# A change to a kernel

A Trainium2 kernel in raw Bass. Each change is traced through the code before it is run; then its result is given, and at the end why.

## The reference

~~~python
import math
import jax, jax.numpy as jnp
from jax import lax
import numpy as np
D_MODEL = 1024
BATCH = 1
SEQ = 512
DEPTH = 2
N_MIXERS = 2
N_ATTN_LAYERS = (DEPTH + 1) // 2
N_POOL_LAYERS = DEPTH // 2
N_HEADS = 8
HEAD_DIM = D_MODEL // N_HEADS // 2
V_DIM = 2 * HEAD_DIM
ATTN_SCALE = HEAD_DIM ** -0.5
Q_BLOCK = 128
POOL_WINDOWS = (2, 4, 8, 16)
N_POOL_GROUPS = len(POOL_WINDOWS)
POOL_GROUP_DIM = D_MODEL // N_POOL_GROUPS
D_FF = 2816
CONV_WIDTH = 3
PLE_DIM = 256
RMS_EPS = 1e-6
kernel_name = "hybrid_diffattn_multipool_convglu_ple"
def rmsnorm(x, g):
    xf = x.astype(jnp.float32)
    inv = lax.rsqrt(jnp.mean(xf * xf, axis=-1, keepdims=True) + RMS_EPS)
    return (xf * inv).astype(x.dtype) * g
def lambda_init_fn(layer_idx):
    return 0.8 - 0.6 * math.exp(-0.3 * layer_idx)
def diff_attention(xn, w_qkv, lam_q1, lam_k1, lam_q2, lam_k2, sub_g, w_o, lambda_init):
    B, S, _ = xn.shape
    qkv = xn @ w_qkv
    q, k, v = jnp.split(qkv, 3, axis=-1)
    q = q.reshape(B, S, N_HEADS, 2, HEAD_DIM).transpose(0, 2, 3, 1, 4)
    k = k.reshape(B, S, N_HEADS, 2, HEAD_DIM).transpose(0, 2, 3, 1, 4)
    v = v.reshape(B, S, N_HEADS, V_DIM).transpose(0, 2, 1, 3)
    lam = (jnp.exp(jnp.sum(lam_q1.astype(jnp.float32) * lam_k1.astype(jnp.float32)))
           - jnp.exp(jnp.sum(lam_q2.astype(jnp.float32) * lam_k2.astype(jnp.float32)))
           + lambda_init)
    n_blocks = S // Q_BLOCK
    q_blocks = q.reshape(B, N_HEADS, 2, n_blocks, Q_BLOCK, HEAD_DIM).transpose(3, 0, 1, 2, 4, 5)
    k_pos = jnp.arange(S)
    def one_block(args):
        q_blk, blk_idx = args
        s = jnp.einsum('bhcqd,bhckd->bhcqk', q_blk, k).astype(jnp.float32) * ATTN_SCALE
        q_pos = blk_idx * Q_BLOCK + jnp.arange(Q_BLOCK)
        causal = k_pos[None, :] <= q_pos[:, None]
        s = jnp.where(causal, s, -jnp.inf)
        a = jax.nn.softmax(s, axis=-1)
        w = (a[:, :, 0] - lam * a[:, :, 1]).astype(v.dtype)
        return jnp.einsum('bhqk,bhkv->bhqv', w, v)
    o = lax.map(one_block, (q_blocks, jnp.arange(n_blocks)))
    o = o.transpose(1, 0, 3, 2, 4).reshape(B, S, N_HEADS, V_DIM)
    o = rmsnorm(o, sub_g) * (1.0 - lambda_init)
    return o.reshape(B, S, N_HEADS * V_DIM) @ w_o
def multiscale_pool(xn, w_pool, b_pool, scale):
    B, S, D = xn.shape
    xf = xn.astype(jnp.float32)
    cs = jnp.cumsum(xf, axis=1)
    count_base = jnp.arange(1, S + 1, dtype=jnp.float32)[None, :, None]
    outs = []
    for g, win in enumerate(POOL_WINDOWS):
        sl = slice(g * POOL_GROUP_DIM, (g + 1) * POOL_GROUP_DIM)
        cs_g = cs[..., sl]
        lag = jnp.pad(cs_g, ((0, 0), (win, 0), (0, 0)))[:, :S]
        mean = (cs_g - lag) / jnp.minimum(count_base, float(win))
        outs.append(mean - xf[..., sl])
    y = jnp.stack(outs, axis=2).astype(xn.dtype)
    y = jnp.einsum('bsgc,gce->bsge', y, w_pool) + b_pool
    return y.reshape(B, S, D) * scale
def conv_glu_ffn(xn, w_up, conv_w, conv_b, w_down):
    u = xn @ w_up
    u = lax.conv_general_dilated(
        u, conv_w[:, None, :].astype(u.dtype), window_strides=(1,),
        padding=((CONV_WIDTH - 1, 0),),
        dimension_numbers=('NWC', 'WIO', 'NWC'),
        feature_group_count=2 * D_FF) + conv_b
    gate, up = jnp.split(u, 2, axis=-1)
    return (jax.nn.silu(gate) * up) @ w_down
def setup_inputs(seed: int = 0) -> dict:
    key = jax.random.key(seed)
    ks = jax.random.split(key, 24)
    f32 = jnp.float32
    def nrm(k, shape, scale):
        return jax.random.normal(k, shape, f32) * scale
    def gain(k, shape):
        return 1.0 + 0.05 * jax.random.normal(k, shape, f32)
    return {
        "x": nrm(ks[0], (BATCH, SEQ, D_MODEL), 1.0),
        "p": nrm(ks[1], (DEPTH, BATCH, SEQ, PLE_DIM), 1.0),
        "mix_norm_g": gain(ks[2], (DEPTH, D_MODEL)),
        "w_qkv": nrm(ks[3], (N_ATTN_LAYERS, D_MODEL, 3 * D_MODEL), D_MODEL ** -0.5),
        "lam_q1": nrm(ks[4], (N_ATTN_LAYERS, HEAD_DIM), 0.1),
        "lam_k1": nrm(ks[5], (N_ATTN_LAYERS, HEAD_DIM), 0.1),
        "lam_q2": nrm(ks[6], (N_ATTN_LAYERS, HEAD_DIM), 0.1),
        "lam_k2": nrm(ks[7], (N_ATTN_LAYERS, HEAD_DIM), 0.1),
        "attn_sub_g": gain(ks[8], (N_ATTN_LAYERS, V_DIM)),
        "w_attn_out": nrm(ks[9], (N_ATTN_LAYERS, N_HEADS * V_DIM, D_MODEL), (N_HEADS * V_DIM) ** -0.5),
        "w_pool": nrm(ks[10], (N_POOL_LAYERS, N_POOL_GROUPS, POOL_GROUP_DIM, POOL_GROUP_DIM), POOL_GROUP_DIM ** -0.5),
        "b_pool": nrm(ks[11], (N_POOL_LAYERS, N_POOL_GROUPS, POOL_GROUP_DIM), 0.02),
        "pool_scale": 0.5 + 0.05 * jax.random.normal(ks[12], (N_POOL_LAYERS, D_MODEL), f32),
        "ffn_norm_g": gain(ks[13], (DEPTH, D_MODEL)),
        "w_up": nrm(ks[14], (DEPTH, D_MODEL, 2 * D_FF), D_MODEL ** -0.5),
        "conv_w": nrm(ks[15], (DEPTH, CONV_WIDTH, 2 * D_FF), CONV_WIDTH ** -0.5),
        "conv_b": nrm(ks[16], (DEPTH, 2 * D_FF), 0.02),
        "w_down": nrm(ks[17], (DEPTH, D_FF, D_MODEL), D_FF ** -0.5),
        "ple_norm_g": gain(ks[18], (DEPTH, D_MODEL)),
        "w_ple_gate": nrm(ks[19], (DEPTH, D_MODEL, D_MODEL), D_MODEL ** -0.5),
        "w_ple_proj": nrm(ks[20], (DEPTH, PLE_DIM, D_MODEL), PLE_DIM ** -0.5),
        "final_norm_g": gain(ks[21], (D_MODEL,)),
    }
def reference(x, p, mix_norm_g, w_qkv, lam_q1, lam_k1, lam_q2, lam_k2, attn_sub_g, w_attn_out,
              w_pool, b_pool, pool_scale, ffn_norm_g, w_up, conv_w, conv_b, w_down,
              ple_norm_g, w_ple_gate, w_ple_proj, final_norm_g):
    h = x
    attn_idx = 0
    pool_idx = 0
    for i in range(DEPTH):
        hn = rmsnorm(h, mix_norm_g[i])
        if i % N_MIXERS == 0:
            mix = diff_attention(hn, w_qkv[attn_idx], lam_q1[attn_idx], lam_k1[attn_idx],
                                 lam_q2[attn_idx], lam_k2[attn_idx], attn_sub_g[attn_idx],
                                 w_attn_out[attn_idx], lambda_init_fn(i))
            attn_idx += 1
        else:
            mix = multiscale_pool(hn, w_pool[pool_idx], b_pool[pool_idx], pool_scale[pool_idx])
            pool_idx += 1
        h = h + mix
        h = h + conv_glu_ffn(rmsnorm(h, ffn_norm_g[i]), w_up[i], conv_w[i], conv_b[i], w_down[i])
        gate = jax.nn.sigmoid(rmsnorm(h, ple_norm_g[i]) @ w_ple_gate[i])
        h = h + gate * (p[i] @ w_ple_proj[i])
    return rmsnorm(h, final_norm_g)
_drawn_inputs = setup_inputs
def setup_inputs(seed=0):
    import zlib
    import numpy as np
    out = dict(_drawn_inputs(seed))
    spreads = {}
    factors = {'lam_k1': 2.706, 'lam_q2': 2.876, 'b_pool': 8.0, 'conv_b': 3.697, 'ple_norm_g': 6.16}
    for name, (base, spread) in spreads.items():
        noise = np.random.default_rng([zlib.crc32(name.encode()), seed]).standard_normal(out[name].shape)
        drawn = base * np.exp(spread * noise) if base else spread * noise
        out[name] = __import__('jax').numpy.asarray(drawn.astype(out[name].dtype))
    for name, factor in factors.items():
        out[name] = (out[name] * factor).astype(out[name].dtype)
    return out
~~~

## The kernel

This version passes the check below. Parts that the changes do not touch are left out, as marked.

~~~python
import math
from contextlib import ExitStack
import numpy as np
import concourse.bass as bass
from concourse import mybir
F32 = mybir.dt.float32
F32R = mybir.dt.float32r
BF16 = mybir.dt.bfloat16
ALU = mybir.AluOpType
ACT = mybir.ActivationFunctionType
AX_X = mybir.AxisListType.X
P = 128
D_MODEL = 1024
SEQ = 512
DEPTH = 2
# ... lines 16 to 25 left out
KT = D_MODEL // P
# ... lines 27 to 29 left out
POOL_KT = D_MODEL // len(POOL_WINDOWS) // P
GROUP = SEQ // P
N_GROUPS = N_HEADS // GROUP
ROW_HEADS = N_HEADS - 1
FFN_PARTS = (8, 8, 6)
SEVEN_PARTS = (0, 1)
SLOTS = 4
WARM_UP = 8
UNIT_BLOCKS = KT
LOOK = 2
PAD = 2
# ... lines 41 to 49 stand in the diff
        nonlocal n, r, results
        phases[name], raws[name], before[name] = (n, units, blocks), r, results
        n, r, results = n + units, r + (units if loads is None else loads), results + gives
    add("v", N_GROUPS * KT // 2, KT, 0)
    add("kq", 2 * N_HEADS, KT, 0)
    add("wo", KT, KT, KT)
    add("emb0", 2, KT, 0)
    for layer in range(DEPTH):
        if layer:
            add("emb1a", 1, KT, 0)
            add("pool", 2, KT, KT)
            add("emb1b", 1, KT, 0)
# ... lines 62 to 68 stand in the diff
    return phases, raws, before, n, r
PHASES, RAWS_BEFORE, RESULTS_BEFORE, N_UNITS, N_RAWS = plan()
SEVEN = {f"down{layer}{part}" for layer in range(DEPTH) for part in SEVEN_PARTS}
def phase_of(n):
    return next(name for name, (first, units, _) in PHASES.items() if first <= n < first + units)
# ... lines 74 to 77 left out
def raw_of(n):
    name = phase_of(n)
    return RAWS_BEFORE[name] + n - PHASES[name][0]
def raw_slot(r):
    return r % SLOTS
# ... lines 83 to 95 stand in the diff
def hybrid_trunk(nc, gain_and_x0, xT, pT, weights, final_gain, columns, out, o_rows):
    with ExitStack() as ctx:
        def sem(name):
            return ctx.enter_context(nc.semaphore(name))
        def sb(name, shape, dt, scope=ctx):
            return scope.enter_context(nc.sbuf_tensor(name, shape, dt))
# ... lines 102 to 110 left out
        wT_hi = sb("wT_hi", [P, CAUSAL], F32R, product)
        wT_lo = sb("wT_lo", [P, CAUSAL], F32R, product)
        q_hi = sb("q_hi", [P, SEQ], F32R, product)
        q_lo = sb("q_lo", [P, SEQ], F32R, product)
# ... lines 115 to 121 stand in the diff
        product.close()
        product = ExitStack()
        before_last_head = sb("before_last_head", [P, N_HEADS - 1, SEQ], F32, product)
# ... lines 125 to 183 left out
        c32 = sb("c32", [P, 2, SEQ], F32, mlp)
        s32 = sb("s32", [P, SEQ], F32, mlp)
        gt = sb("gt", [P, (SHARES + 1) * HALF], F32, mlp)
# ... lines 187 to 192 left out
        hi_done, lo_done, unit_done, evac_done = sem("hi_done"), sem("lo_done"), sem("unit_done"), sem("evac_done")
# ... lines 194 to 198 left out
        lam_prod, lam_sum, lam_exp, lam_diff, lam_done, subg_done = (
            sem("lam_prod"), sem("lam_sum"), sem("lam_exp"), sem("lam_diff"), sem("lam_done"), sem("subg_done"))
        xhi_done, x_ready, sq_done, acc_done = sem("xhi_done"), sem("x_ready"), sem("sq_done"), sem("acc_done")
        ones_done, parts_done, oparts_done = sem("ones_done"), sem("parts_done"), sem("oparts_done")
        ss_done, rms_done, icol_done, diag_done, spread_done, inv_done = (
            sem("ss_done"), sem("rms_done"), sem("icol_done"), sem("diag_done"), sem("spread_done"), sem("inv_done"))
        v_mm, vhi_done, vlo_done = sem("v_mm"), sem("vhi_done"), sem("vlo_done")
        qhi_done, qlo_done, k32_done, khi_done, klo_done = (
            sem("qhi_done"), sem("qlo_done"), sem("k32_done"), sem("khi_done"), sem("klo_done"))
        scores_done, max_done, neg_done, exp_done = sem("scores_done"), sem("max_done"), sem("neg_done"), sem("exp_done")
        rsum_done, ratio_done, oeps_done, w_done = sem("rsum_done"), sem("ratio_done"), sem("oeps_done"), sem("w_done")
        w_T, wthi_done, wtlo_done = sem("w_T"), sem("wthi_done"), sem("wtlo_done")
        pv_done, o32_done, osq_done, oss_done, ovar_done, orms_done, oicol_done, odiag_done, ospread_done = (
            sem("pv_done"), sem("o32_done"), sem("osq_done"), sem("oss_done"), sem("ovar_done"), sem("orms_done"),
# ... lines 213 to 219 stand in the diff
            sem("gmul_done"), sem("ghi_done"), sem("glo_done"))
        emb_mm, emb_done, arg_done, sig_done, ple_done = (
            sem("emb_mm"), sem("emb_done"), sem("arg_done"), sem("sig_done"), sem("ple_done"))
        bs_done, h_biased = sem("bs_done"), sem("h_biased")
        band_one, band_below, band_set, band_diff, band_done, edge_done = (
            sem("band_one"), sem("band_below"), sem("band_set"), sem("band_diff"), sem("band_done"), sem("edge_done"))
        z_mm, zhi_done, zlo_done, pool_mm = sem("z_mm"), sem("zhi_done"), sem("zlo_done"), sem("pool_mm")
        h_T, h_copied, gate_mm, gate_done, gated_done, h_added = (
            sem("h_T"), sem("h_copied"), sem("gate_mm"), sem("gate_done"), sem("gated_done"), sem("h_added"))
        first_sq, second_sq, piece_sq, last_sq, token_total, token_var, frms_done, finv_done, gain_in, gained_done = (
            sem("first_sq"), sem("second_sq"), sem("piece_sq"), sem("last_sq"), sem("token_total"), sem("token_var"), sem("frms_done"),
            sem("finv_done"), sem("gain_in"), sem("gained_done"))
        y_dve, y_act, out_done = sem("y_dve"), sem("y_act"), sem("out_done")
# ... lines 233 to 266 left out
        first_sum = small[:, 84:88]
# ... lines 268 to 295 left out
        WO_BANKS = (1, 0, 7, 3)
        WT_BANKS = [(0, 512), (512, 384), (896, 384)]
        def combos_before(name, quad):
# ... lines 299 to 305 stand in the diff
        def look_of(part):
            return LOOK + 1 if part in SEVEN_PARTS else LOOK
        half = [slice(0, HEAD_DIM), slice(HEAD_DIM, P)]
        FIRST_KQ = PHASES["kq"][0]
        block = ctx.enter_context(nc.Block())
        @block.sync
        def _(sp):
            def load(r):
                return sp.dma_start(w_raw[raw_slot(r)][:, :], weights[r, :, :])
            for k in range(2):
                half_unit = slice(k * SEQ, (k + 1) * SEQ)
                arrived = raw_in[0] if k else half_in
                sp.dma_start(w_raw[0][:, half_unit], weights[0, :, half_unit]).then_inc(arrived, 16)
                sp.dma_start(h[:, k + 1, :], xT[k]).then_inc(x_in[k + 1], 16)
            for n in range(1, SLOTS):
                load(n).then_inc(raw_in[n], 16)
                for k in range(2 * n + 1, min(2 * n + 3, KT)):
                    sp.dma_start(h[:, k, :], xT[k - 1]).then_inc(x_in[k], 16)
            sp.dma_start(params[:, :, :], columns[:, :, :]).then_inc(par_in, 16)
            sp.dma_start(p_raw[:, :, :], pT.rearrange("j p s -> p j s")).then_inc(p_in, 16)
            for r in range(SLOTS, N_RAWS):
# ... lines 327 to 333 stand in the diff
                src = emb[:, :, :].rearrange("p (x t) c -> p t x c", x=2)[:, t, halves, :]
                dst = out_view[:, t, :].rearrange("p (x c) -> p x c", x=2)[:, halves, :]
                sp.dma_start(dst, src).then_inc(out_done, 16)
            for t in range(TT - 1):
                sp.wait_ge(y_dve, 2 * (t + 1))
                store(t, slice(0, 2))
            sp.wait_ge(y_act, 1)
            store(TT - 1, slice(0, 1))
            sp.wait_ge(out_done, 16 * (TT + 1))
        @block.scalar
        def _(act):
            def split_hi(n, a=0):
                if n >= N_UNITS:
                    return
                if phase_of(n) in SEVEN:
                    return seven_hi(n)
                s, w, r = slot_of(n), blocks_of(n) * P, raw_of(n)
                act.wait_ge(raw_in[raw_slot(r)], landed(r, a))
                if n >= SLOTS:
                    act.wait_ge(unit_done, SLOTS * a + n - SLOTS + 1)
                act.activation(w_hi[s][:, 0:w], w_raw[raw_slot(r)][:, 0:w], ACT.Copy).then_inc(hi_done, 1)
            def seven_hi(n):
# ... lines 356 to 362 stand in the diff
                elif step == "S1":
                    act.wait_ge(s1_done, nth)
                    src = w_sum
                elif step == "S2":
                    act.wait_ge(s2_done, nth)
                    src = w_sum
                elif step == "S3":
                    act.wait_ge(s3_done, nth)
                    src = w_raw[raw_slot(quad_raw(name, quad, "A21"))]
                else:
                    act.wait_ge(s4_done, nth)
                    src = w_sum
                act.wait_ge(unit_done, n - SLOTS + 1)
# ... lines 376 to 463 left out
            def exps(hd):
                for qt in range(TT):
                    w = (qt + 1) * P
                    act.wait_ge(neg_done, 2 * hd + qt // 2 + 1)
                    for c in range(2):
                        at = key_off(qt)
# ... lines 470 to 501 left out
            def loop(name, body):
                bodies = PHASES[name][1] // SLOTS
                with act.Fori(0, bodies - 1) as a:
                    body(a)
                body(bodies - 1)
            def look_hi(name, u, a):
                n = PHASES[name][0] + u + look_of(int(name[-1]))
                if isinstance(a, int):
                    split_hi(n + SLOTS * a)
                else:
                    split_hi(n, a)
# ... lines 513 to 549 left out
            for layer in range(DEPTH):
# ... lines 551 to 581 left out
                for part, tiles in enumerate(FFN_PARTS):
                    name = f"up{layer}{part}"
                    pairs = layer * FT + done
                    def up_body(a):
                        for v in range(2):
                            j = 2 * a + v + done
                            pair = 2 * a + v + pairs
                            for c in range(2):
                                look_hi(name, 2 * v + c, a)
                                last_tap(a, v, c)
                                if c == 0:
                                    act.wait_ge(conv_done, 2 * pair + 1)
                                    act.activation(s32[:, :], c32[:, 0, :], ACT.Silu).then_inc(silu_done, 1)
                            act.wait_ge(gmul_done, pair + 1)
                            act.activation(g_hi[:, 2 * a + v, :], g32[:, :], ACT.Copy).then_inc(ghi_done, 1)
                    def last_tap(a, v, c):
                        j = 2 * a + v + done
                        act.wait_ge(evac_done, SLOTS * a + result_of(name, 2 * v + c))
                        act.activation(c32[:, c, :], u32[:, c, PAD:PAD + SEQ], ACT.Identity,
                                       scale=tap(layer, 2, j + c * FT),
                                       bias=conv_bias(layer, j + c * FT)).then_inc(tap_done, 1)
                    def silu(a, v):
                        pair = 2 * a + v + pairs
                        act.wait_ge(conv_done, 2 * pair + 1)
                        act.activation(s32[:, :], c32[:, 0, :], ACT.Silu).then_inc(silu_done, 1)
# ... lines 607 to 644 stand in the diff
                if layer == DEPTH - 1:
                    break
                name = f"ple{layer}"
                norm = NORM_PLE0
                split_hi(PHASES[name][0] + LOOK)
                rms_of(norm)
                split_hi(PHASES[name][0] + LOOK + 1)
                split_hi(PHASES[name][0] + LOOK + 2)
                inverse(norm)
                for m in range(KT):
                    act.wait_ge(arg_done, KT * layer + m + 1)
                    act.activation(s32[:, :], c32[:, 0, :], ACT.Sigmoid).then_inc(sig_done, 1)
# ... lines 657 to 675 left out
            def table(function):
                at = next(tables)
# ... lines 678 to 790 left out
        def _(dve):
            def split_lo(n, a=0):
                if n >= N_UNITS:
                    return
                if phase_of(n) in SEVEN:
                    return seven_lo(n)
                s, w = slot_of(n), blocks_of(n) * P
                dve.wait_ge(hi_done, SLOTS * a + n + 1)
                dve.tensor_tensor(w_lo[s][:, 0:w], w_raw[raw_slot(raw_of(n))][:, 0:w], w_hi[s][:, 0:w].bitcast(F32),
                                  ALU.subtract).then_inc(lo_done, 1)
            def first_sum(name, quad):
                for block in ("A21", "A22"):
                    r = quad_raw(name, quad, block)
                    dve.wait_ge(raw_in[raw_slot(r)], landed(r))
                a21, a22 = (w_raw[raw_slot(quad_raw(name, quad, b))][:, :] for b in ("A21", "A22"))
                n = PHASES[name][0] + len(STEPS) * quad
                if quad:
                    dve.wait_ge(lo_done, n - 1)
                dve.tensor_tensor(w_sum[:, :], a21, a22, ALU.add).then_inc(s1_done, 1)
            def seven_lo(n):
                name = phase_of(n)
                quad, at = divmod(n - PHASES[name][0], len(STEPS))
                step = STEPS[at]
                a11, a21 = (w_raw[raw_slot(quad_raw(name, quad, b))][:, :] for b in ("A11", "A21"))
                src = {"S1": w_sum[:, :], "S2": w_sum[:, :], "S4": w_sum[:, :], "S3": a21}.get(step)
                if src is None:
                    src = w_raw[raw_slot(quad_raw(name, quad, step))][:, :]
                dve.wait_ge(hi_done, n + 1)
                dve.tensor_tensor(w_lo[slot_of(n)][:, :], src, w_hi[slot_of(n)][:, :].bitcast(F32),
                                  ALU.subtract).then_inc(lo_done, 1)
# ... lines 821 to 828 stand in the diff
                a11, a21 = (w_raw[raw_slot(quad_raw(name, quad, b))][:, :] for b in ("A11", "A21"))
                dve.wait_ge(s1_done, combos_before(name, quad) + 1)
                dve.tensor_tensor(a21, a11, a21, ALU.subtract).then_inc(s3_done, 1)
            def fourth_sum(name, quad):
                dve.wait_ge(s2_done, combos_before(name, quad) + 1)
                dve.wait_ge(lo_done, PHASES[name][0] + len(STEPS) * quad + STEPS.index("S2") + 1)
                a12 = w_raw[raw_slot(quad_raw(name, quad, "A12"))]
                dve.tensor_tensor(w_sum[:, :], a12[:, :], w_sum[:, :], ALU.subtract).then_inc(s4_done, 1)
# ... lines 837 to 845 stand in the diff
                dve.tensor_tensor(dst, bank[BANK_OF[quad][b]][:, :].rearrange("p (m c) -> p m c", m=2), dst,
                                  ALU.add).then_inc(evac_done, 1)
            dve.wait_ge(const_done, 3)
            dve.tensor_copy(ones_r[:, :], ones[:, :]).then_inc(ones_done, 1)
            def x_low(norm, m, g, hi=x_hi, lo=x_lo):
                dve.wait_ge(xhi_done, KT * norm + m + 1)
                dve.scalar_tensor_tensor(out=lo[:, m, :], in0=h[:, m, :], scalar=g, in1=hi[:, m, :].bitcast(F32),
                                         op0=ALU.mult, op1=ALU.subtract).then_inc(x_ready, 1)
# ... lines 854 to 958 left out
            def softmax_first(hd):
                for qt in range(TT):
                    dve.wait_ge(scores_done, 3 * hd + max(qt, 1))
                    at, w = key_off(qt), (qt + 1) * P
# ... lines 963 to 968 left out
            def softmax_second(hd):
                for pair in range(2):
                    tiles = slice(2 * pair, 2 * pair + 2)
# ... lines 972 to 977 left out
                    for qt in (2 * pair, 2 * pair + 1):
                        at, w = key_off(qt), (qt + 1) * P
# ... lines 980 to 998 left out
            def output_inverse(hp):
                nth = hp - ROW_HEADS
# ... lines 1001 to 1076 left out
            def loop(name, body):
                bodies = PHASES[name][1] // SLOTS
                with dve.Fori(0, bodies - 1) as a:
                    body(a)
                body(bodies - 1)
            def look_lo(name, u, a):
                n = PHASES[name][0] + u + look_of(int(name[-1]))
                if isinstance(a, int):
                    split_lo(n + SLOTS * a)
                else:
                    split_lo(n, a)
# ... lines 1088 to 1093 left out
            for layer in range(DEPTH):
# ... lines 1095 to 1131 left out
                for part, tiles in enumerate(FFN_PARTS):
                    name = f"up{layer}{part}"
                    pairs = layer * FT + done
                    def evacuate(a, v, c):
                        n = PHASES[name][0] + 2 * v + c
                        dve.wait_ge(unit_done, SLOTS * a + n + 1)
                        dve.tensor_tensor(u32[:, c, PAD:], bank[2 * v + c][:, :], inv[:, :],
                                          ALU.mult).then_inc(evac_done, 1)
                    def convolve(a, v, c):
                        j = 2 * a + v + done
                        pair = 2 * a + v + pairs
                        dve.wait_ge(tap_done, 2 * pair + c + 1)
                        dve.scalar_tensor_tensor(
                            out=c32[:, c, :], in0=u32[:, c, PAD - 1:PAD - 1 + SEQ],
                            scalar=tap(layer, 1, j + c * FT), in1=c32[:, c, :],
                            op0=ALU.mult, op1=ALU.add).then_inc(conv1_done, 1)
                        dve.wait_ge(conv1_done, 2 * pair + c + 1)
                        dve.scalar_tensor_tensor(
                            out=c32[:, c, :], in0=u32[:, c, PAD - 2:PAD - 2 + SEQ],
                            scalar=tap(layer, 0, j + c * FT), in1=c32[:, c, :],
                            op0=ALU.mult, op1=ALU.add).then_inc(conv_done, 1)
                    def up_body(a):
                        for v in range(2):
                            pair = 2 * a + v + pairs
                            for c in range(2):
                                evacuate(a, v, c)
                                look_lo(name, 2 * v + c, a)
                                convolve(a, v, c)
                            dve.wait_ge(silu_done, pair + 1)
                            dve.wait_ge(conv_done, 2 * pair + 2)
                            dve.tensor_tensor(g32[:, :], s32[:, :], c32[:, 1, :], ALU.mult).then_inc(gmul_done, 1)
# ... lines 1163 to 1208 stand in the diff
                            dve.tensor_tensor(gt[:, 5 * HALF:7 * HALF].rearrange("p (x c) -> p x c", x=2),
                                              gt[:, 4 * HALF:5 * HALF].rearrange("p (o c) -> p o c", o=1).broadcast_to((P, 2, HALF)),
# ... lines 1211 to 1241 stand in the diff
                if layer == DEPTH - 1:
                    break
                name = f"ple{layer}"
                norm = NORM_PLE0
                split_lo(PHASES[name][0] + LOOK)
                inverse(norm)
                if layer == 0:
                    dve.wait_ge(band_set, 2 * G)
                    for mat, width in ((band32, P), (edge32, EDGE)):
                        dve.tensor_tensor(mat[:, :, 0:width], mat[:, :, 0:width],
                                          ident[:, 0:width].rearrange("p (o c) -> p o c", o=1).broadcast_to((P, G, width)),
                                          ALU.subtract).then_inc(band_diff, 1)
# ... lines 1254 to 1337 left out
        def _(pe):
# ... lines 1339 to 1443 left out
            def head_transposes(hp):
                pe.wait_ge(w_done, TT * (hp + 1))
                for kt in range(TT):
                    for qt in range(kt, TT):
                        b = min(kt, 2)
                        at = wt_off(kt) + (qt - kt) * P - WT_BANKS[b][0]
# ... lines 1450 to 1453 left out
            def head_product(hp, dst):
                g, cols = hp // GROUP, slice(hp % GROUP * P, (hp % GROUP + 1) * P)
                for kt in range(TT):
                    pe.wait_ge(wtlo_done, 3 * hp + min(kt, 2) + 1)
                    at, w = wt_off(kt), (TT - kt) * P
# ... lines 1459 to 1465 left out
            def output_spread(hp):
                nth = hp - ROW_HEADS
# ... lines 1468 to 1557 left out
            def embedding(n, layer, m):
# ... lines 1559 to 1570 left out
                exact(bank[4 + m % 3][:, :], parts).then_inc(unit_done if m % TT == TT - 1 else emb_mm, 1)
            def seven_products(name, layer, part, pairs):
# ... lines 1573 to 1575 left out
                def product(quad, at, ks, opens, closes):
                    step = STEPS[at]
                    n = first + len(STEPS) * quad + at
                    w1, w0, at_share = w_hi[slot_of(n)], w_lo[slot_of(n)], slice(SHARE[step] * HALF, (SHARE[step] + 1) * HALF)
                    dst = bank[BANK_OF[quad][INTO[step]]]
# ... lines 1581 to 1587 stand in the diff
                            pe.wait_ge(evac_done, result_of(name, {"A11": 0, "S1": 6, "A12": 5}[step]))
                    for m in range(2):
                        for j in ks:
                            if quad == 0 and m == 0:
                                pe.wait_ge(glo_done, pairs + 2 * j + odd + 1)
                            cols = slice((GROUP * m + j) * P, (GROUP * m + j + 1) * P)
                            out = dst[:, m * HALF:(m + 1) * HALF]
                            begins = step in ("A11", "S1", "A12") and m == 0 and j == 0
# ... lines 1596 to 1619 left out
            for layer in range(DEPTH):
                if layer:
# ... lines 1622 to 1624 left out
                    def pool_product(half, t):
# ... lines 1626 to 1635 left out
                        for g in range(2):
                            tiles = [half * TT + g * POOL_KT + k for k in range(POOL_KT)]
# ... lines 1638 to 1677 left out
                for part, tiles in enumerate(FFN_PARTS):
                    name = f"up{layer}{part}"
                    def up_body(a, first):
# ... lines 1681 to 1762 left out
def layout(x, p, mix_norm_g, w_qkv, lam_q1, lam_k1, lam_q2, lam_k2, attn_sub_g, w_attn_out,
           w_pool, b_pool, pool_scale, ffn_norm_g, w_up, conv_w, conv_b, w_down,
           ple_norm_g, w_ple_gate, w_ple_proj, final_norm_g):
    def unit(rows, width):
        k = rows.shape[0] // P
        block = rows.reshape(k, P, width).transpose(1, 0, 2).reshape(P, k * width)
        return np.pad(block, ((0, 0), (0, UNIT_BLOCKS * P - k * width)))
    def columns_of(w, n):
# ... lines 1771 to 1779 stand in the diff
        v = qkv[:, 2 * D_MODEL + g * SEQ:2 * D_MODEL + (g + 1) * SEQ]
        units += [unit(v[k * P:(k + 2) * P], SEQ) for k in range(0, KT, 2)]
    for hd in range(N_HEADS):
        for which in (1, 0):
            at = which * D_MODEL + hd * P
            units.append(unit(qkv[:, at:at + P], P))
# ... lines 1786 to 1789 left out
    for layer in range(DEPTH):
# ... lines 1791 to 1796 left out
        for part, tiles in enumerate(FFN_PARTS):
# ... lines 1798 to 1843 left out
~~~

## The check

Each version is built for the chip and then run in the instruction-level simulator with its race detector on. The run must end, and the outputs must be finite and agree with the reference within bounds. A version can fail by a data race, a semaphore race, a deadlock, NaN or inf, wrong values, a read of memory that it has not written, or a refusal by the build. The simulator fills memory that was never written with NaN and refuses most reads of bytes that still belong to an earlier tile. The race detector takes semaphore waits and drains, with what follows from them, as order. Queue order serves between TensorE's matmuls and transposes, except in the row-tile case below; on another engine it does not order a compute instruction's write after an earlier compute instruction's read, whatever the distance. It also counts as data races, when nothing orders them, two engines on one PSUM bank and 32-partition quadrant, reads included; two matmuls from different row tiles of one tiling mode into one bank and quadrant; and two Pool instructions in which different Q7 cores both read or both write the same 16 partitions, the cores being counted from each operand's start partition. A wait on an engine's compute instruction covers its earlier compute instructions. Most reads of SBUF or PSUM bytes last written under another tensor's name are refused, padding included.

## Change 1, to the kernel above

~~~diff
--- before.py
+++ after.py
@@ -41,9 +41,9 @@
 EDGE = max(POOL_WINDOWS)
 BAND = P + EDGE
 STEPS = ("A11", "S1", "S2", "A12", "S3", "S4", "A22")
-RAWS = ("A11", "A12", "A21", "A22")
-FREED_BY = {"A11": 5, "A12": 5, "A21": 5, "A22": 7}
-QUADS = 2
+RAWS = (("A11", "A21", "A12", "A22"), ("A11", "A21", "A22", "A12"))
+FREED_BY = {"A11": 5, "A21": 5, "A22": 7, "A12": 6}
+QUADS, BLOCKS = 2, 4
 def plan():
     phases, raws, before, n, r, results = {}, {}, {}, 0, 0, 0
     def add(name, units, blocks, gives, loads=None):
@@ -62,7 +62,7 @@
         for part, tiles in enumerate(FFN_PARTS):
             add(f"up{layer}{part}", 2 * tiles, KT, 2 * tiles)
             if part in SEVEN_PARTS:
-                add(f"down{layer}{part}", QUADS * len(STEPS), KT, QUADS * len(STEPS), QUADS * len(RAWS))
+                add(f"down{layer}{part}", QUADS * len(STEPS), KT, QUADS * len(STEPS), QUADS * BLOCKS)
             else:
                 add(f"down{layer}{part}", KT, tiles, KT)
         add(f"ple{layer}", KT, KT, 0 if layer else KT)
@@ -83,13 +83,13 @@
 def landed(r, a=0):
     return 16 * (r // SLOTS + 1) + 16 * a
 def quad_raw(name, quad, block):
-    return RAWS_BEFORE[name] + len(RAWS) * quad + RAWS.index(block)
+    return RAWS_BEFORE[name] + BLOCKS * quad + RAWS[quad].index(block)
 def raw_freed(r):
     name = next(p for p in reversed(PHASES) if RAWS_BEFORE[p] <= r)
     at = r - RAWS_BEFORE[name]
     if name in SEVEN:
-        quad, block = divmod(at, len(RAWS))
-        return PHASES[name][0] + len(STEPS) * quad + FREED_BY[RAWS[block]]
+        quad, block = divmod(at, BLOCKS)
+        return PHASES[name][0] + len(STEPS) * quad + FREED_BY[RAWS[quad][block]]
     return PHASES[name][0] + at + 1
 def result_of(name, u):
     return RESULTS_BEFORE[name] + u + 1
@@ -115,7 +115,7 @@
         product.close()
         product = ExitStack()
         HALF = SEQ // 2
-        B11, T1, B21, B22, T3, T2, T4, SHARES = range(8)
+        T1, B11, B21, B22, T2, T3, T4, SHARES = range(8)
         PAIRS = max(FFN_PARTS) // 2
         gs_hi = sb("gs_hi", [P, PAIRS, SHARES * HALF], F32R, product)
         gs_lo = sb("gs_lo", [P, PAIRS, SHARES * HALF], F32R, product)
@@ -213,7 +213,7 @@
             sem("oicol_done"), sem("odiag_done"), sem("ospread_done"))
         opow_done, orow_out, orow_in = sem("opow_done"), sem("orow_out"), sem("orow_in")
         onorm_done, ohi_done, olo_done = sem("onorm_done"), sem("ohi_done"), sem("olo_done")
-        gmul_half, pair_t, t_done = sem("gmul_half"), sem("pair_t"), sem("t_done")
+        pair_t, t_done = sem("pair_t"), sem("t_done")
         s1_done, s2_done, s3_done, s4_done = sem("s1_done"), sem("s2_done"), sem("s3_done"), sem("s4_done")
         pad_zero, tap_done, conv1_done, conv_done, silu_done, gmul_done, ghi_done, glo_done = (
             sem("pad_zero"), sem("tap_done"), sem("conv1_done"), sem("conv_done"), sem("silu_done"),
@@ -299,7 +299,8 @@
             return QUADS * sorted(SEVEN).index(name) + quad
         def nth_seven_tile(layer, part):
             return (layer * len(SEVEN_PARTS) + SEVEN_PARTS.index(part)) * FFN_PARTS[0]
-        READS = (("X", 0, 0), ("Z", 1, 1), ("X", 0, 1), ("Y", 0, 0), ("X", 1, 1), ("Z", 0, 1), ("X", 1, 0))
+        READS = (("X", 0, 0, "A11"), ("X", 0, 1, "S2"), ("Z", 1, 1, "S1"), ("Y", 0, 0, "A12"),
+                 ("X", 1, 1, "S3"), ("Z", 0, 1, "S4"), ("X", 1, 0, "A22"))
         SHARE = {"A11": B11, "S1": T1, "S2": T2, "A12": B21, "S3": T3, "S4": B22, "A22": T4}
         INTO = {"A11": "X", "S1": "Z", "S2": "X", "A12": "Y", "S3": "X", "S4": "Z", "A22": "X"}
         BANK_OF = ({"X": 4, "Z": 5, "Y": 6}, {"X": 7, "Z": 4, "Y": 5})
@@ -327,7 +328,11 @@
                 if r == RAWS_BEFORE["up12"] + 2 * SLOTS:
                     sp.wait_ge(unit_done, PHASES["up12"][0] + 1)
                     sp.dma_start(gain_b[:, :], final_gain[:, :]).then_inc(gain_in, 16)
-                sp.wait_ge(lo_done, raw_freed(r - SLOTS))
+                summed = next((name for name in SEVEN if quad_raw(name, 0, "A12") == r - SLOTS), None)
+                if summed:
+                    sp.wait_ge(s4_done, combos_before(summed, 0) + 1)
+                else:
+                    sp.wait_ge(lo_done, raw_freed(r - SLOTS))
                 load(r).then_inc(raw_in[raw_slot(r)], 16)
             out_view = out.rearrange("b (t p) d -> p (b t) d", p=P)
             def store(t, halves):
@@ -356,7 +361,7 @@
                 name = phase_of(n)
                 quad, at = divmod(n - PHASES[name][0], len(STEPS))
                 step, nth = STEPS[at], combos_before(name, quad) + 1
-                if step in RAWS:
+                if step in RAWS[quad]:
                     r = quad_raw(name, quad, step)
                     act.wait_ge(raw_in[raw_slot(r)], landed(r))
                     src = w_raw[raw_slot(r)]
@@ -607,38 +612,32 @@
                     def high_shares(a, v):
                         act.wait_ge(t_done, 2 * a + v + nth_seven_tile(layer, part) + 1)
                         to, src = (slice(B21 * HALF, SHARES * HALF), gt[:, 3 * HALF:]) if v else (
-                            slice(0, B21 * HALF), gt[:, HALF:3 * HALF])
+                            slice(0, B21 * HALF), gt[:, 0:B21 * HALF])
                         act.activation(gs_hi[:, a, to], src, ACT.Copy).then_inc(ghi_done, 1)
-                    def seven_body(a):
-                        ends = isinstance(a, int) and a == tiles // 2 - 1
-                        look_hi(name, 0, a)
-                        last_tap(a, 0, 0)
-                        look_hi(name, 1, a)
-                        silu(a, 0)
-                        last_tap(a, 0, 1)
-                        if ends:
-                            high_shares(a, 0)
-                            look_hi(name, 2, a)
-                        else:
-                            look_hi(name, 2, a)
-                            high_shares(a, 0)
-                        last_tap(a, 1, 0)
-                        silu(a, 1)
-                        if ends:
-                            look_hi(name, 3, a)
-                        last_tap(a, 1, 1)
-                        if ends:
-                            split_hi(PHASES[f"down{layer}{part}"][0] + 3)
-                        else:
-                            look_hi(name, 3, a)
-                        high_shares(a, 1)
-                    loop(name, seven_body if part in SEVEN_PARTS else up_body)
                     if part in SEVEN_PARTS:
                         n = PHASES[f"down{layer}{part}"][0]
+                        look_hi(name, 0, 0)
+                        for a in range(tiles // 2):
+                            last_tap(a, 0, 0)
+                            look_hi(name, 1, a)
+                            silu(a, 0)
+                            last_tap(a, 0, 1)
+                            high_shares(a, 0)
+                            last_tap(a, 1, 0)
+                            look_hi(name, 2, a)
+                            silu(a, 1)
+                            look_hi(name, 3, a)
+                            last_tap(a, 1, 1)
+                            if a < tiles // 2 - 1:
+                                look_hi(name, 0, a + 1)
+                            else:
+                                split_hi(n + 3)
+                            high_shares(a, 1)
                         for k in range(4, QUADS * len(STEPS) + look_of(part + 1)):
                             split_hi(n + k)
                         done += tiles
                         continue
+                    loop(name, up_body)
                     norm = (NORM_PLE1 if layer else NORM_PLE0) if part == LAST else None
                     residual_phase(f"down{layer}{part}", norm, layer, PLE)
                     done += tiles
@@ -821,8 +820,6 @@
                 if step == "S1":
                     dve.wait_ge(lo_done, n + 1)
                     dve.tensor_tensor(w_sum[:, :], w_sum[:, :], a11, ALU.subtract).then_inc(s2_done, 1)
-                if step == "S2" and quad:
-                    third_sum(name, quad)
                 if step == "A12" and quad:
                     fourth_sum(name, quad)
             def third_sum(name, quad):
@@ -837,9 +834,9 @@
             def seven_read(name, k):
                 n = PHASES[name][0]
                 quad, at = divmod(k, len(READS))
-                b, row, tokens = READS[at]
+                b, row, tokens, step = READS[at]
                 first = GROUP * quad + row
-                dve.wait_ge(unit_done, n + k + 1)
+                dve.wait_ge(unit_done, n + len(STEPS) * quad + STEPS.index(step) + 1)
                 if at:
                     dve.wait_ge(evac_done, result_of(name, k - 1))
                 dst = h[:, first:first + 3:2, tokens * HALF:(tokens + 1) * HALF]
@@ -1163,46 +1160,16 @@
                             dve.wait_ge(ghi_done, pair + 1)
                             dve.tensor_tensor(g_lo[:, 2 * a + v, :], g32[:, :], g_hi[:, 2 * a + v, :].bitcast(F32),
                                               ALU.subtract).then_inc(glo_done, 1)
-                    def seven_body(a):
-                        down = f"down{layer}{part}"
-                        ends = isinstance(a, int) and a == tiles // 2 - 1
-                        evacuate(a, 0, 0)
-                        look_lo(name, 0, a)
-                        convolve(a, 0, 0)
-                        evacuate(a, 0, 1)
-                        look_lo(name, 1, a)
-                        convolve(a, 0, 1)
-                        shares(a, 0)
-                        if ends:
-                            first_sum(down, 0)
-                        evacuate(a, 1, 0)
-                        low_shares(a, 0)
-                        convolve(a, 1, 0)
-                        if ends:
-                            look_lo(name, 2, a)
-                        evacuate(a, 1, 1)
-                        look_lo(name, 3 if ends else 2, a)
-                        convolve(a, 1, 1)
-                        if ends:
-                            seven_read(down, 0)
-                        shares(a, 1)
-                        if ends:
-                            split_lo(PHASES[down][0] + 3)
-                            seven_read(down, 1)
-                        else:
-                            look_lo(name, 3, a)
-                        low_shares(a, 1)
                     def shares(a, v):
                         pair = 2 * a + v + pairs
                         nth = a + nth_seven_tile(layer, part) // 2
                         dve.wait_ge(silu_done, pair + 1)
                         dve.wait_ge(conv_done, 2 * pair + 2)
                         if v == 0:
-                            dve.tensor_tensor(gt[:, 0:HALF], s32[:, HALF:], c32[:, 1, HALF:], ALU.mult).then_inc(gmul_half, 1)
-                            dve.tensor_tensor(gt[:, HALF:SEQ], s32[:, 0:HALF], c32[:, 1, 0:HALF], ALU.mult).then_inc(gmul_done, 1)
-                            dve.wait_ge(gmul_half, nth + 1)
+                            dve.tensor_tensor(gt[:, HALF:3 * HALF], s32[:, :], c32[:, 1, :], ALU.mult).then_inc(gmul_done, 1)
                             dve.wait_ge(gmul_done, pair + 1)
-                            dve.tensor_tensor(gt[:, SEQ:3 * HALF], gt[:, 0:HALF], gt[:, HALF:SEQ], ALU.subtract).then_inc(t_done, 1)
+                            dve.tensor_tensor(gt[:, 0:HALF], gt[:, 2 * HALF:3 * HALF], gt[:, HALF:2 * HALF],
+                                              ALU.subtract).then_inc(t_done, 1)
                         else:
                             dve.tensor_tensor(gt[:, 3 * HALF:5 * HALF], s32[:, :], c32[:, 1, :], ALU.mult).then_inc(gmul_done, 1)
                             dve.wait_ge(gmul_done, pair + 1)
@@ -1211,31 +1178,68 @@
                                               gt[:, 0:4 * HALF].rearrange("p (x c) -> p x c", x=2)[:, :, 0:HALF],
                                               ALU.subtract).then_inc(pair_t, 1)
                             dve.wait_ge(pair_t, nth + 1)
-                            dve.tensor_tensor(gt[:, 7 * HALF:], gt[:, 3 * HALF:4 * HALF], gt[:, 6 * HALF:7 * HALF],
+                            dve.tensor_tensor(gt[:, 7 * HALF:], gt[:, 3 * HALF:4 * HALF], gt[:, 5 * HALF:6 * HALF],
                                               ALU.subtract).then_inc(t_done, 1)
                     def low_shares(a, v):
                         to, src = (slice(B21 * HALF, SHARES * HALF), gt[:, 3 * HALF:]) if v else (
-                            slice(0, B21 * HALF), gt[:, HALF:3 * HALF])
+                            slice(0, B21 * HALF), gt[:, 0:B21 * HALF])
                         dve.wait_ge(ghi_done, 2 * a + v + pairs + 1)
                         dve.tensor_tensor(gs_lo[:, a, to], src, gs_hi[:, a, to].bitcast(F32), ALU.subtract).then_inc(glo_done, 1)
-                    loop(name, seven_body if part in SEVEN_PARTS else up_body)
                     if part in SEVEN_PARTS:
                         down = f"down{layer}{part}"
                         n, steps = PHASES[down][0], QUADS * len(STEPS)
+                        for a in range(tiles // 2):
+                            ends = a == tiles // 2 - 1
+                            evacuate(a, 0, 0)
+                            look_lo(name, 0, a)
+                            if a:
+                                low_shares(a - 1, 1)
+                            convolve(a, 0, 0)
+                            if ends:
+                                look_lo(name, 1, a)
+                            evacuate(a, 0, 1)
+                            if ends:
+                                first_sum(down, 0)
+                            else:
+                                look_lo(name, 1, a)
+                            convolve(a, 0, 1)
+                            shares(a, 0)
+                            evacuate(a, 1, 0)
+                            low_shares(a, 0)
+                            convolve(a, 1, 0)
+                            look_lo(name, 2, a)
+                            evacuate(a, 1, 1)
+                            look_lo(name, 3, a)
+                            convolve(a, 1, 1)
+                            if ends:
+                                seven_read(down, 0)
+                            shares(a, 1)
+                        split_lo(n + 3)
                         third_sum(down, 0)
+                        low_shares(tiles // 2 - 1, 1)
+                        split_lo(n + 4)
+                        seven_read(down, 1)
                         fourth_sum(down, 0)
-                        split_lo(n + 4)
                         seven_read(down, 2)
                         split_lo(n + 5)
+                        split_lo(n + 6)
                         seven_read(down, 3)
-                        for k in range(6, steps + look_of(part + 1)):
+                        seven_read(down, 4)
+                        split_lo(n + 7)
+                        first_sum(down, 1)
+                        seven_read(down, 5)
+                        seven_read(down, 6)
+                        split_lo(n + 8)
+                        seven_read(down, 7)
+                        split_lo(n + 9)
+                        third_sum(down, 1)
+                        for k in range(10, steps + look_of(part + 1)):
                             split_lo(n + k)
                             if k - 2 < steps:
                                 seven_read(down, k - 2)
-                            if k == len(STEPS):
-                                first_sum(down, 1)
                         done += tiles
                         continue
+                    loop(name, up_body)
                     norm = (NORM_PLE1 if layer else NORM_PLE0) if part == LAST else None
                     residual_phase(f"down{layer}{part}", norm, layer, PLE)
                     done += tiles
@@ -1581,7 +1585,7 @@
                     odd = 0 if step in ("A11", "S1") else 1
                     if opens:
                         pe.wait_ge(lo_done, n + 1)
-                        read_before = {"S2": 1, "S3": 3, "S4": 2, "A22": 5}.get(step)
+                        read_before = {"S2": 1, "S3": 2, "S4": 3, "A22": 5}.get(step)
                         if read_before:
                             pe.wait_ge(evac_done, result_of(name, len(READS) * quad + read_before - 1))
                         elif quad:
@@ -1771,9 +1775,10 @@
         return [unit(w[:, m * P:(m + 1) * P], P) for m in range(n)]
     def quads(rows):
         tiles = rows.reshape(-1, 2, P, KT, P)
+        place = {"A11": (0, 0), "A12": (0, 1), "A21": (1, 0), "A22": (1, 1)}
         return [np.concatenate([tiles[j, parity, :, GROUP * quad + 2 * pair + second] for pair in range(2) for j in range(len(tiles))],
                                axis=1)
-                for quad in range(QUADS) for second, parity in ((0, 0), (0, 1), (1, 0), (1, 1))]
+                for quad in range(QUADS) for second, parity in (place[block] for block in RAWS[quad])]
     units = []
     qkv = w_qkv[0]
     for g in range(N_GROUPS):
~~~

### Trace

1. Hunks in order.
   - `RAWS` becomes one block order per quad, `FREED_BY` changes, and `BLOCKS` = 4 appears.
   - `plan`, `quad_raw` and `raw_freed` follow that.
   - The share enum is permuted (T1, B11, B21, B22, T2, T3, T4).
   - Semaphore `gmul_half` goes.
   - `READS` swaps entries 1 and 2 and names its step.
   - SP waits `s4_done` for quad 0's A12 slot.
   - `seven_hi` uses `RAWS[quad]`.
   - ACT's seven body is unrolled and reordered.
   - `seven_lo` loses `third_sum`, and `seven_read` waits by step.
   - DVE's body is unrolled, `gt` is relaid and the tail is scheduled by hand.
   - PE's `read_before` is changed for S3 and S4.
   - `quads` emits the new order.

2. Does the host layout agree with `quad_raw`? The old order A11, A12, A21, A22 was (0,0), (0,1), (1,0), (1,1). `place` gives those same pairs by name. Quad 0 is now A11, A21, A12, A22 in slots 0 to 3; quad 1 has A22 in slot 2 and A12 in slot 3. Loads before each phase are multiples of four except through pairs of emb units, and slot use goes through `r % SLOTS` everywhere, so the relation r to r−4 is position to position. Consistent.

3. Is `gt` arithmetic right? With H = 256, v=0 writes product halves B11 to gt1 and B12 to gt2, then gt0 = gt2 − gt1 = B12 − B11 = T1, as before. v=1 writes B21, B22 to gt3, gt4. The broadcast subtract reads blocks 0 and 2 of `gt[:, 0:4 * HALF]`: gt5 = B22 − T1 = T2, gt6 = B22 − B12 = T3. Then gt7 = gt3 − gt5 = B21 − T2 = T4. Copies: gs0..1 from gt0..1 are T1, B11; gs2..6 from gt3..7 are B21, B22, T2, T3, T4. This equals the enum. The tile still has eight halves, so gt7 is inside it.

4. Are `gt` overwrites ordered, now that `low_shares(a-1, 1)` is delayed past `evacuate(a,0,0)`? `shares(a,0)` writes gt0..2. Their readers are `high_shares(a-1,0)`, met by the `ghi_done` wait in `low_shares(a-1,0)`; that low share itself, the T1 subtract and the broadcast subtract, all covered by `dve.wait_ge(pair_t, nth + 1)`. `shares(a,1)` writes gt3..7; `low_shares(a-1,1)` waited for ACT's read, and its own read is covered by the later `gmul_done` wait inside `shares(a,0)`. The gt7 subtract's reads precede `t_done`, which ACT awaited before that `ghi_done`. Each overwrite has a wait.

5. c32, s32 and u32 under the new order. `last_tap(a,1,0)` still follows `high_shares(a,0)`, whose `t_done` comes after DVE read s32 and c32 and after `silu_done`. `last_tap(a+1,0,0)` follows `high_shares(a,1)` likewise. `evacuate(a,1,c)` follows the `conv_done` wait in `shares(a,0)`; `evacuate(a+1,0,c)` follows the one in `shares(a,1)`. tap_done was awaited in `convolve`, so ACT's u32 reads are over.

6. Weight order. `look_of` is 3 for parts 0 and 1. ACT issues unit 3 first, then 4, 5, 6, 7 at a=0; at a=3 units 16, 17, 18 (A11, S1, S2), then `split_hi(n + 3)`. DVE issues 3, 4, 5, 6 at a=0, and at a=3 units 15, A11, S1, S2, then n+3, n+4, and so on. The same sequence, so hi_done and lo_done counts stand. The early `look_hi(0, a + 1)` needs unit 4a+3 done; its lo split was `look_lo(0, a)`, already issued, so there is no circle.

7. Last body, can it lock? `first_sum(down, 0)` needs A21 and A22; A22's load waits for unit 15's lo, done by `look_lo(0, 3)` earlier. S1 hi on ACT waits s1_done, given before `shares(3,0)`. S2 hi waits s2_done, given in DVE's `look_lo(2)` after convolve(1,0), whose tap ACT issued beforehand. `convolve(1,1)` needs the last tap, which ACT issues after S2 hi, and DVE's `look_lo(3)` precedes that convolve. `seven_read(down, 0)` needs A11, with only even shares (`odd` = 0): `low_shares(3,0)` is done. No cycle.

8. Tail, quad 0. `third_sum` releases S3 hi, which needs unit n done. `low_shares(3,1)` precedes `split_lo(n + 4)` and `seven_read(down, 1)`, now the S2 read at unit_done n+3; S2 needs odd shares and read 0, both supplied. `fourth_sum` waits s2_done and S2's lo before overwriting w_sum. Read 2 is Z after S1. n+5 needs s4_done; n+6 needs S2 done. Read 3 needs A12, read 4 needs S3, which waits two reads. All are behind DVE.

9. PE waits against PSUM. X is read at positions 0 (A11), 1 (S2), 4 (S3), 6; Z at 2 (S1) and 5 (S4). S3 into X needs read 1: `"S3": 2` means result index 1. S4 into Z needs read 2: `"S4": 3`. A22 needs read 4: `5`. Quad 1's S1 into bank 4 waits index 6, and its A12 into bank 5 waits index 5, still the last X and Z reads. The page on PSUM in the Trainium skill calls two engines in one bank and quadrant an error; these waits keep PE's next write after DVE's read. The sums keep their targets: only (0,1) and (1,1) changed turn. The `product` issue order is partly left out; the printed waits do not depend on a changed close order.

10. Tail, quad 1. A11 and A21 loads wait lo n+5; A22's wait s4_done; A12's wait lo n+7. All precede `first_sum(down, 1)` or `split_lo(n + 10)`. `first_sum` overwrites w_sum after lo count n+6, that is S4's lo. Reads 5 and 6 need S4 and A22 with reads 2 and 4 done. S1 hi needs S2-to-S3 progress already met by read 4. n+9 needs count n+6, met by read 5. `third_sum(down, 1)` precedes n+11, the only use. From k=10, read k−2 runs 8 to 13; at k=13 read 11 needs S3, which waits index 8, and at k=15 read 13 needs A22, which waits index 11. All fit.

11. Are slots freed late enough? A11 and A21 at lo 5: both last used by `third_sum` and S3's hi and lo. A22 at 7: its own lo. Quad 1's A12 at 6: S4's lo follows `fourth_sum`. Quad 0's A12: `s4_done` follows A12's hi and lo. `combos_before(summed, 0) + 1` equals the count `fourth_sum` reaches, since it increments once per quad. The `third_sum` overwrite of A21 waits s1_done.

12. Removed names: both printed uses of `gmul_half` are gone. The other users of `RAWS` and `READS` are printed and adapted; left-out lines cannot be checked.

13. Weighing: no fault was found. The riskiest new access is the load of quad 1's A22 over quad 0's A12, closed by `sp.wait_ge(s4_done, combos_before(summed, 0) + 1)`. The hand-written DVE tail is next, and it came out free of cycles. The forecast is that the version passes, with some residual risk in the unseen PE order.

Verdict before the run: it passes the check (chance of passing: 87 in 100).

### Result

The version passed the check. It also gave the right result on a Trainium2 chip.

## Why change 1 passed

A near version gave wrong values:

~~~text
output 0 (1, 512, 1024): relative error 5.648e-01 (under 2e-2 is asked for); farthest at (0, 245, 978): -1.4771106243133545 for 1.9609545469284058
~~~

From that version to this one (the hunks that bear on the fault; 6 others are left out):

~~~diff
--- before.py
+++ after.py
@@ -42,7 +42,7 @@
 BAND = P + EDGE
 STEPS = ("A11", "S1", "S2", "A12", "S3", "S4", "A22")
-RAWS = ("A11", "A21", "A22", "A12")
+RAWS = (("A11", "A21", "A12", "A22"), ("A11", "A21", "A22", "A12"))
 FREED_BY = {"A11": 5, "A21": 5, "A22": 7, "A12": 6}
-QUADS = 2
+QUADS, BLOCKS = 2, 4
 def plan():
     phases, raws, before, n, r, results = {}, {}, {}, 0, 0, 0
@@ -84,11 +84,11 @@
     return 16 * (r // SLOTS + 1) + 16 * a
 def quad_raw(name, quad, block):
-    return RAWS_BEFORE[name] + len(RAWS) * quad + RAWS.index(block)
+    return RAWS_BEFORE[name] + BLOCKS * quad + RAWS[quad].index(block)
 def raw_freed(r):
     name = next(p for p in reversed(PHASES) if RAWS_BEFORE[p] <= r)
     at = r - RAWS_BEFORE[name]
     if name in SEVEN:
-        quad, block = divmod(at, len(RAWS))
-        return PHASES[name][0] + len(STEPS) * quad + FREED_BY[RAWS[block]]
+        quad, block = divmod(at, BLOCKS)
+        return PHASES[name][0] + len(STEPS) * quad + FREED_BY[RAWS[quad][block]]
     return PHASES[name][0] + at + 1
 def result_of(name, u):
@@ -1765,7 +1776,8 @@
     def quads(rows):
         tiles = rows.reshape(-1, 2, P, KT, P)
+        place = {"A11": (0, 0), "A12": (0, 1), "A21": (1, 0), "A22": (1, 1)}
         return [np.concatenate([tiles[j, parity, :, GROUP * quad + 2 * pair + second] for pair in range(2) for j in range(len(tiles))],
                                axis=1)
-                for quad in range(QUADS) for second, parity in ((0, 0), (0, 1), (1, 0), (1, 1))]
+                for quad in range(QUADS) for second, parity in (place[block] for block in RAWS[quad])]
     units = []
     qkv = w_qkv[0]
~~~

The likeliest break is the agreement between two separate lists: the block order the kernel assumes and the order the host packs. `quad_raw` turns a name into a raw index with `RAWS[quad].index(block)`. In the passing version `quads` emits `place[block] for block in RAWS[quad]`, so the weights follow the same order in both quads.

The near version had `RAWS = ("A11", "A21", "A22", "A12")` while `quads` still emitted `((0, 0), (0, 1), (1, 0), (1, 1))`, which is A11, A12, A21, A22. Index 1, read as A21, held A12; index 2, read as A22, held A21; index 3, read as A12, held A22. Every load is in bounds and every wait is met, so no race or NaN is required: the seven products combine the wrong blocks. That fits the finite output with relative error 5.648e-01. The message names only a position, but the mismatch alone must spoil the `down` products.

Before the change, `RAWS` and the fixed tuple in `quads` agreed. The deciding rule comes from the code: the packing order must equal the index order.

Timing is kept by the `s4_done` wait for quad 0's A12 and the `FREED_BY` counts elsewhere.

The trace in hindsight. The forecast was right. Step 2 decided it: it compared `place` with the old tuple and tied the packing to `quad_raw`, the fault of the near version.

Step 2 is false in "in slots 0 to 3": 8 + 16 + 8 + 2 loads precede `up00` and 16 more precede `down00`, so A11 has raw index 50 and slot 2; the four blocks take slots 2, 3, 0, 1. In quad 1, "A22 in slot 2 and A12 in slot 3" should be slots 0 and 1. All four seven-product phases start at slot 2. Its "except through pairs of emb units" also misses `pool`, whose 2 loads help bring the count before `up10` to 114; the relation of r to r−4 does not depend on it.

Steps 9 and 12 left PE's product order and other users of `RAWS` and `READS` to unprinted lines; the pass settles them for the check.

To carry over. When a change reorders the blocks a kernel looks up by name, compare that order, for each quad, with the order in which the host layout packs them.
